# A change to a kernel

A Trainium2 kernel in raw Bass. Each change is traced through the code before it is run; then its result is given, and at the end why.

## The inputs

From the reference program:

~~~python
D_MODEL = 1024
BATCH = 1
SEQ = 512
DEPTH = 2
HEAD_DIM = 64
A_HEADS = 8
A_KV_HEADS = 2
A_GROUP = A_HEADS // A_KV_HEADS
A_WINDOW = 128
A_BLOCK = 128
A_BAND_BLOCKS = 3
B_HEADS = 8
GRID_W = 64
B_MAX_ROWS = 8
B_WIN_C = 16
B_QBLOCK_C = 16
B_KBAND_C = 32
FFN_HIDDEN = -(-8 * D_MODEL // (3 * 256)) * 256
ROPE_THETA = 10000.0
EPS = 1e-6
NEG = -1e30
A_Q_W = A_HEADS * HEAD_DIM
A_KV_W = A_KV_HEADS * HEAD_DIM
B_W = B_HEADS * HEAD_DIM
IN_WIDTHS = [A_Q_W, A_KV_W, A_KV_W, B_W, B_W, B_W, D_MODEL, D_MODEL]
IN_COLS = sum(IN_WIDTHS)
IN_SPLITS = np.cumsum(IN_WIDTHS)[:-1].tolist()
RET_HEADS = 4
RET_HEAD_DIM = 128
RET_WIDTH = RET_HEADS * RET_HEAD_DIM
RET_CHUNK = 128
ROPE_BASE = 10000.0
HGRN_HEADS = 4
HGRN_HEAD_DIM = 128
HGRN_WIDTH = HGRN_HEADS * HGRN_HEAD_DIM
HGRN_CHUNK = 32
CONV_WIDTH = 512
CONV_KERNEL = 31
N_BRANCH = 3
D_FF = 2816
FFN_CONV_KERNEL = 3
ALPHA = (2.0 * DEPTH) ** 0.25
BETA = (8.0 * DEPTH) ** -0.25
LN_EPS = 1e-5
D_IN = sum(IN_SEGMENTS)
def setup_inputs(seed=0):
    out = dict(first_inputs(seed))
    for name, value in second_inputs(seed + 1).items():
        if name != "x":
            out[name + "_2"] = value
    return out
def setup_inputs(seed=0):
    import zlib
    import numpy as np
    out = dict(_drawn_inputs(seed))
    spreads = {}
    factors = {'attn_norm_g': 2.806,
     'q_norm_a': 8.0,
     'k_norm_a': 8.0,
     'sink_a': 8.0,
     'q_norm_b': 6.513,
     'k_norm_b': 6.383,
     'conv_ln_g_2': 2.845,
     'conv_ln_b_2': 2.936}
    for name, (base, spread) in spreads.items():
        noise = np.random.default_rng([zlib.crc32(name.encode()), seed]).standard_normal(out[name].shape)
        drawn = base * np.exp(spread * noise) if base else spread * noise
        out[name] = __import__('jax').numpy.asarray(drawn.astype(out[name].dtype))
    for name, factor in factors.items():
        out[name] = (out[name] * factor).astype(out[name].dtype)
    return out
~~~

## The kernel

This version passes the check below. Parts that the changes do not touch are left out, as marked.

~~~python
import numpy as np
import concourse.bass as bass
from concourse import mybir
P = 128
SEQ = 512
TT = SEQ // P
D = 1024
DC = D // P
DEPTH = 2
PANEL = 2048
RAW_SLOTS = 2
SPLIT_SLOTS = 2
EPS1 = 1e-6
EPS2 = 1e-5
NEG = -1e30
ALPHA = (2.0 * DEPTH) ** 0.25
FFN_CHUNKS = 22
FFN_PARTS = ((0, 8), (8, 8), (16, 6))
A_HEADS = 8
REL_ROW, REL_ROWS, REL_PAD = 31, 15, 16
CONV_K = 31
LEVELS = (1, 2, 4, 8, 16, 32, 64)
# ... lines 23 to 25 left out
ALU = mybir.AluOpType
ACT = mybir.ActivationFunctionType
# ... lines 28 to 30 left out
def offsets(widths):
    out, at = {}, 0
    for k, w in widths.items():
        out[k] = at
        at += w
    return out, at
# ... lines 37 to 40 left out
    def __init__(self, sems, known):
        self.sems, self.known = sems, known
        self.count, self.found = {e: 0 for e in sems}, {}
    def mark(self, eng, *names):
        self.count[eng] += 1
        for name in names:
            assert name not in self.found, name
            self.found[name] = (eng, self.count[eng])
        return self.sems[eng], 1
    def after(self, *name):
        if self.known is None:
            return self.sems["pe"], 1
        eng, count = self.known[name]
        return self.sems[eng], count
class Ring:
    def __init__(self, n, first=0):
        self.n, self.first, self.i, self.owner, self.slot, self.prev = n, first, 0, {}, {}, {}
    def take(self, name):
        s = self.first + self.i % self.n
        self.i += 1
        assert name not in self.slot, name
        self.slot[name], self.prev[name] = s, self.owner.get(s)
        self.owner[s] = name
class Schedule:
    def __init__(self):
        self.items, self.loads, self.splits = [], [], []
        self.wide, self.small, self.long = Ring(3, 0), Ring(4, 3), Ring(1, 7)
        self.tmp = {}
        self.last_use = {}
        self.planned = []
        self.panels = 0
    def add(self, *item):
        self.items.append(item)
    def split_ahead(self, upto):
        while len(self.splits) < min(upto, len(self.planned)):
            src, words = self.planned[len(self.splits)]
            self.splits.append(self.panels)
            self.panels += 1
            self.loads.append(("w", src, words, len(self.splits) - 1))
            self.add("split", len(self.splits) - 1, words)
    def bias(self, l, h):
        self.loads.append(("bias", (l, h), 0, None))
    def raw(self, src, name):
        self.loads.append(("ada", src, PANEL, name))
        self.panels += 1
        return self.panels - 1
    def product(self, n, nk, width, cols, rhs, k_outer=False, gap=None):
        self.split_ahead(n + SPLIT_SLOTS)
        for _, job in cols:
# ... lines 90 to 102 left out
        for i, (cc, job) in enumerate(cols):
            for k0 in range(0, nk, 4):
                def piece(i=i, cc=cc, job=job, k0=k0):
                    if i == 0 and k0 == 0:
                        self.split_ahead(n + SPLIT_SLOTS)
                    if k0 == 0:
                        self.wide.take(job)
                    self.add("mm", n, width, [(k, cc, job) for k in range(k0, min(nk, k0 + 4))], nk, rhs)
                    if then and k0 + 4 >= nk:
                        then(job)
                yield piece
    def temp(self, ring, n, name):
        self.tmp.setdefault(ring, Ring(n)).take(name)
    def bank(self, job):
        return next(r.slot[job] for r in (self.wide, self.small, self.long) if job in r.slot)
    def before(self, name):
        return next(r.prev[name] for r in (self.wide, self.small, self.long, *self.tmp.values()) if name in r.slot)
def plan_panels(s, per_layer, narrow):
    for l in range(DEPTH):
        for i in range(per_layer):
            s.planned.append((l * per_layer + i, narrow.get(i, PANEL)))
PANELS1, PANELS2, ADA_PANELS = 63, 76, 24
NARROW_WORDS = FFN_PARTS[-1][1] * 256
PROJ_WORDS = 4 * 256
def rms_sum(s, l, w, c):
    if c == 0:
        s.small.take(("ss", l, w))
    s.temp("sq", 2, ("sq", l, w, c))
    s.add("ssq", l, w, c)
def rms_apply(s, l, w):
    s.temp("rs", 2, ("rs", l, w))
    s.add("rstd", l, w)
    for k in range(DC):
        s.temp("hf", 2, ("hf", l, w, k))
        s.add("h", l, w, k)
# ... lines 138 to 147 left out
        def evacuate(c):
            if c == 5 or c >= 14:
                s.temp("vf", 2, ("vf", l, c))
            else:
                s.temp("sq", 2, ("sq", l, c))
                s.temp("qn", 4, ("qn", l, c))
            s.add("evz", l, c)
# ... lines 155 to 183 left out
        def gap(pieces=1):
            for _ in range(pieces):
                if todo:
                    todo.pop(0)()
        def ada_panel():
            if ada[0] < ADA_PANELS:
                job = ("ada", l, ada[0])
                idx = s.raw(l * ADA_PANELS + ada[0], job)
                s.wide.take(job)
                s.add("ada", l, ada[0], idx)
                s.add("evada", l, ada[0])
                ada[0] += 1
        lag = []
        for p in range(3, 9):
            def then(job):
                evacuate(job[2])
                lag.append(job[2])
                if len(lag) > 2:
                    finish(lag.pop(0))
# ... lines 203 to 257 left out
    def gated(job):
        s.temp("sg", 2, ("sg", l, br, job[3]))
        s.add("evgate", l, br, job[3])
    def mixed(job):
        c = job[3]
        if br == 0:
            s.temp("ym", 8, ("ym", l, c))
        else:
            s.temp("mt", 2, ("mt", l, br, c))
        s.add("evmix", l, br, c)
# ... lines 268 to 297 left out
def out_stages(s, n, l, summed):
    for p in range(4):
        s.product(n, 8, 256, [(j, ("out", l, 2 * p + j)) for j in range(2)], ("M", l), k_outer=(p == 0))
        n += 1
        for c in (2 * p, 2 * p + 1):
            s.add("evout", l, c)
        for c in (2 * p - 2, 2 * p - 1):
            if c >= 0:
                summed(c)
    summed(6)
    summed(7)
    return n
# ... lines 310 to 373 left out
        def gap():
            if conv:
                run(conv.pop(0))
            if chain:
                run(chain.pop(0))
        def finish(branch, h):
            while any(it[2:4] == (branch, h) for it in chain):
                run(chain.pop(0))
# ... lines 382 to 428 left out
def mean_sum(s, l, w, c):
    if c == 0:
        s.small.take(("mn", l, w))
    s.add("lnsum", l, w, c)
def layer_norm_stages(s, l, w, after):
    s.small.take(("ss", l, w))
    for k in range(DC):
        s.temp("sq", 2, ("sq", l, w, k))
        s.add("lnc", l, w, k)
    s.temp("rs", 2, ("rs", l, w))
    s.add("rstd", l, w)
    for k in range(DC):
        s.add("lnx", l, w, k)
        if after:
            s.temp("hf", 2, ("hf", *after, k))
            s.add("h", *after, k)
def psum_banks(nc, tag):
    return [nc.psum_tensor(f"bank{b}_{tag}", [P, 512], F32) for b in range(8)]
class Map:
    def __init__(self, nc, tag, at, end):
        self.nc, self.tag, self.at, self.end = nc, tag, at, end
    def put(self, name, shape, dtype=F32):
        words = int(np.prod(shape[1:]))
        t = self.nc.alloc_sbuf_tensor_at(f"{name}_{self.tag}", shape, dtype, offset=self.at)
        self.at += (words * 4 + 31) // 32 * 32
        assert self.at <= self.end, (name, self.at, self.end)
        return t
    def region(self, nbytes):
        r = Map(self.nc, self.tag, self.at, self.at + nbytes)
        self.at += nbytes
        assert self.at <= self.end, (self.at, self.end)
        return r
    def again(self, start, end):
        return Map(self.nc, self.tag, start, end)
def perm_out(ap):
    return ap.rearrange("p (c r) -> p r c", r=8)
def token_tiles(t):
    if t == 0:
        return (1, 0), 384
    if t == TT - 1:
        return (3, 2), 0
    return (t - 1, t, t + 1), 128
SC_AT = (0, 256, 640, 1024)
class Common:
    def __init__(self, nc, tag, s, steps, keep, mem, landed):
        self.nc, self.tag, self.s, self.steps, self.keep, self.landed = nc, tag, s, steps, keep, landed
        self.raw = [mem.put(f"raw{i}", [P, PANEL]) for i in range(RAW_SLOTS)]
        self.whi = [mem.put(f"whi{i}", [P, PANEL], R32) for i in range(SPLIT_SLOTS)]
        self.wlo = [mem.put(f"wlo{i}", [P, PANEL], R32) for i in range(SPLIT_SLOTS)]
        self.Hhi = mem.put("Hhi", [P, DC, SEQ], R32)
        self.Hlo = mem.put("Hlo", [P, DC, SEQ], R32)
    def reuse(self, eng, name):
        prev = self.s.before(name)
        if prev is not None:
            eng.wait_ge(*self.steps.after("free", prev))
    def wait_landed(self, eng, i):
        eng.wait_ge(self.landed[i % RAW_SLOTS], 16 * (i // RAW_SLOTS + 1))
    def load_panels(self, sp, weights, ada, load_bias=None):
        panels = []
        for kind, src, words, who in self.s.loads:
            if kind == "bias":
                load_bias(*src)
                continue
# ... lines 492 to 498 left out
    def split_hi(self, act, n, words):
        i = self.s.splits[n]
        self.wait_landed(act, i)
        if n >= SPLIT_SLOTS:
            act.wait_ge(*self.steps.after(*self.s.last_use[n - SPLIT_SLOTS]))
        self.nc.scalar.activation(self.whi[n % SPLIT_SLOTS][:, 0:words], self.raw[i % RAW_SLOTS][:, 0:words],
                                  ACT.Copy).then_inc(*self.steps.mark("act", ("whi", n)))
    def split_lo(self, dve, n, words):
        i = self.s.splits[n]
        dve.wait_ge(*self.steps.after("whi", n))
        self.nc.vector.tensor_tensor(self.wlo[n % SPLIT_SLOTS][:, 0:words], self.raw[i % RAW_SLOTS][:, 0:words],
                                     self.whi[n % SPLIT_SLOTS][:, 0:words].bitcast(F32),
                                     ALU.subtract).then_inc(*self.steps.mark("dve", ("wlo", n)))
    def products(self, pe, seen, n, width, pieces, nk, rhs):
        slot = n % SPLIT_SLOTS
        whi = self.whi[slot][:, 0:PANEL].rearrange("p (k n) -> p k n", n=width)
        wlo = self.wlo[slot][:, 0:PANEL].rearrange("p (k n) -> p k n", n=width)
        if ("w", n) not in seen:
            seen.add(("w", n))
            pe.wait_ge(*self.steps.after("whi", n))
            pe.wait_ge(*self.steps.after("wlo", n))
        for k, cc, job in pieces:
            xhi, xlo, ready = self.operand(rhs, k)
            if k == 0:
                self.reuse(pe, job)
            if ready not in seen:
                seen.add(ready)
                pe.wait_ge(*self.steps.after(*ready))
# ... lines 527 to 533 left out
    def operand(self, rhs, k):
        if rhs[0] == "H":
            return self.Hhi[:, k], self.Hlo[:, k], ("h",) + rhs[1:] + (k,)
        if rhs[0] == "Y":
            c = 4 * rhs[2] + k
            return self.Uhi[:, c], self.Ulo[:, c], ("y", rhs[1], c, "split")
        if rhs[0] == "M":
            return self.Mhi[:, k], self.Mlo[:, k], ("m", rhs[1], k)
        return self.Uhi[:, k], self.Ulo[:, k], ("u", rhs[1], FFN_PARTS[rhs[2]][0] + k)
    def out_of(self, job):
        return self.bank[self.s.bank(job)]
    def slot(self, ring, name):
        return self.s.tmp[ring].slot[name]
    def root(self, act, dve, job, rs, scale, eps):
        nc, steps = self.nc, self.steps
        tile = self.rs[self.slot("rs", rs)][:]
        if act is not None:
            self.reuse(act, rs)
            act.wait_ge(*steps.after(*job))
            nc.scalar.activation(tile, self.out_of(job)[:], ACT.Sqrt, bias=self.keep.eps[eps][:, 0:1],
                                 scale=scale).then_inc(*steps.mark("act", ("root",) + rs, ("free", job)))
        if dve is not None:
            dve.wait_ge(*steps.after("root", *rs))
            nc.vector.reciprocal(tile, tile).then_inc(*steps.mark("dve", ("recip",) + rs))
        return tile
def gate_stage(k, act, l, br, c):
    s, steps = k.s, k.steps
    job, sg = ("gate", l, br, c), ("sg", l, br, c)
    act.wait_ge(*steps.after(*job))
    k.reuse(act, sg)
    k.nc.scalar.activation(k.sg[k.slot("sg", sg)][:], k.out_of(job)[:], ACT.Sigmoid)\
        .then_inc(*steps.mark("act", sg, ("free", job)))
def mix_stage(k, eng, which, l, br, last, c):
    nc, steps = k.nc, k.steps
    job, sg, ym, mt = ("yp", l, br, c), ("sg", l, br, c), ("ym", l, c), ("mt", l, br, c)
# ... lines 569 to 586 left out
def split_stage(k, eng, which, src, hi, lo, ready, name, frees):
    nc, steps = k.nc, k.steps
    if which == "act":
        eng.wait_ge(*steps.after(*ready))
        nc.scalar.activation(hi, src, ACT.Copy).then_inc(*steps.mark("act", ("hi",) + name))
    if which == "pool":
        eng.wait_ge(*steps.after("hi", *name))
        nc.gpsimd.tensor_tensor(lo, src, hi.bitcast(F32), ALU.subtract)\
            .then_inc(*steps.mark("pool", name, ("free", frees)))
def build_tables(nc, dve, act, steps, name, pos_i, inv, tmp, cos, sin, known_pos):
    TWO_PI = 2.0 * np.pi
# ... lines 598 to 600 left out
    MAGIC = 12582912.0
    ang, n, r = tmp
    if dve is not None:
        dve.wait_ge(*known_pos)
        nc.vector.tensor_copy(n, pos_i).then_inc(*steps.mark("dve", (name, "pos")))
# ... lines 606 to 637 left out
    def __init__(self, nc, mem):
        self.X = mem.put("X", [P, DC, SEQ])
        self.mod = mem.put("mod", [P, DEPTH, 48])
        self.ident = mem.put("ident", [P, P])
        self.ones = mem.put("ones", [P, P])
        self.eps = {EPS1: mem.put("eps1", [P, 1]), EPS2: mem.put("eps2", [P, 1])}
def rms_square(k, act, l, w, c):
    steps = k.steps
    sq = ("sq", l, w, c)
    k.reuse(act, sq)
    if l > 0 or w == "ffn":
        act.wait_ge(*steps.after("x", l, w, c))
    k.nc.scalar.activation(k.sq[k.slot("sq", sq)][:], k.keep.X[:, c], ACT.Square).then_inc(*steps.mark("act", sq))
def square_sum(k, pe, l, w, c):
    steps = k.steps
    sq, job = ("sq", l, w, c), ("ss", l, w)
    if c == 0:
        k.reuse(pe, job)
    pe.wait_ge(*steps.after(*sq))
    names = [("free", sq)] + ([job] if c == DC - 1 else [])
    k.nc.tensor.matmul(k.out_of(job)[:], k.keep.ones[:], k.sq[k.slot("sq", sq)][:], start=(c == 0), stop=(c == DC - 1),
                       skip_group_check=True).then_inc(*steps.mark("pe", *names))
def block_one(nc, io, known, banks=None):
    from contextlib import ExitStack
    s = schedule_one()
    with ExitStack() as ctx:
        def sem(name):
            return ctx.enter_context(nc.semaphore(name + "_1"))
        sems = {e: sem(e + "_steps") for e in ("pe", "act", "dve", "pool")}
        steps = Steps(sems, known)
# ... lines 668 to 671 left out
        keep = io["keep"]
# ... lines 673 to 686 left out
        QA, KD, VA = mem.put("QA", [P, 4, SEQ]), mem.put("KD", [P, 2, SEQ]), mem.put("VA", [P, TT, P])
# ... lines 688 to 691 left out
        QB, KB, VB = mem.put("QB", [P, 4, SEQ]), mem.put("KB", [P, 4, SEQ]), mem.put("VB", [P, TT, 4 * P])
# ... lines 693 to 698 left out
        def shared(name, start, count):
            m = mem.again(start, start + count * SEQ * 4)
            return [m.put(f"{name}{i}", [P, SEQ]) for i in range(count)]
# ... lines 702 to 705 left out
        k.rs = shared("rs", bm_at, 2)
# ... lines 707 to 715 left out
        after, mark, slot, reuse = steps.after, steps.mark, k.slot, k.reuse
        X = keep.X
# ... lines 718 to 722 left out
        def vcol(l, name, c=0):
            j = V1[name] + c
            return vec[:, l, j:j + 1]
        def ktile(t):
            return slice(t * P, (t + 1) * P)
        def evacuate_pt(eng, l, h, t):
            n = len(token_tiles(t)[0]) * P
            name = ("pt", l, h, t)
            eng.wait_ge(*after("tp", l, h, t))
            reuse(eng, name)
            dst, src = pt[slot("pt", name)][:, 0:n], k.out_of(("tp", l, h, t))[:, 0:n]
            if t % 2 == 1:
                nc.scalar.activation(dst, src, ACT.Copy).then_inc(*mark("act", name, ("free", ("tp", l, h, t))))
            else:
                nc.vector.tensor_copy(dst, src).then_inc(*mark("dve", name, ("free", ("tp", l, h, t))))
        block = ctx.enter_context(nc.Block())
        @block.sync
        def _(sp):
            def load_bias(l, h):
                reuse(sp, ("bias", l, h))
                base = REL_PAD + (l * 8 + h - A_HEADS) * REL_ROWS * REL_ROW + 7 * REL_ROW - 16
                for r in range(8):
                    src = bass.AP(tensor=d["rel"].tensor, offset=base - REL_ROW * r,
                                  ap=[[1, 16], [REL_ROW, 8], [1, 48]])
                    sp.dma_start(rel[h % 2][r:P:8], src).then_inc(bias_landed[h % 2], 16)
            for dst, src in ((X[:], d["x"]), (keep.ones[:], d["ones"]), (vec[:], d["vec1"]),
                             (keep.eps[EPS1][:], d["eps1"])):
                sp.dma_start(dst, src).then_inc(const_landed, 16)
            k.load_panels(sp, d["w1"], d["wada"], load_bias)
# ... lines 752 to 782 left out
        def _(act):
            rest = ((keep.ident[:], d["ident"]), (bd64[:], d["bd64"]), (rot64[:], d["rot64"]), (condr[:], d["c"]),
                    (bada[:], d["bada"]), (maskA[:], d["maskA"]), (maskB[:], d["maskB"]), (invt[:], d["inv64"]),
                    (keep.eps[EPS2][:], d["eps2"]), (pos_i[:], d["pos1"].partition_broadcast(P)))
            assert len(rest) == NREST
            for dst, src in rest:
                act.dma_start(dst, src).then_inc(rest_landed, 16)
            act.wait_ge(const_landed, 16 * NCONST1)
            for kind, *a in s.items:
                if kind == "tables":
                    act.wait_ge(rest_landed, 16 * NREST)
                    nc.scalar.activation(cond[:], condr[:], ACT.Sigmoid).then_inc(*mark("act", ("condsig",)))
                    build_tables(nc, None, act, steps, "tab1", None, None, [t[:] for t in tab_tmp], cos[:], sin[:], None)
                elif kind == "split":
                    k.split_hi(act, *a)
                elif kind == "ssq":
                    rms_square(k, act, *a)
                elif kind == "rstd":
                    l, w = a
                    k.root(act, None, ("ss", l, w), ("rs", l, w), 1.0 / D, EPS1)
                elif kind == "h":
                    l, w, c = a
                    split_stage(k, act, "act", hf[slot("hf", ("hf", l, w, c))][:], k.Hhi[:, c], k.Hlo[:, c],
                                ("hf", l, w, c), ("h", l, w, c), None)
                elif kind == "evz":
                    l, c = a
                    z = k.out_of(("z", l, c))[:]
                    act.wait_ge(*after("z", l, c))
                    if c == 5 or c >= 14:
# ... lines 812 to 822 left out
                        g = vcol(l, "q_a")
                    elif c == 4:
                        g = vcol(l, "k_a")
                    else:
                        g = vcol(l, "q_b" if c < 10 else "k_b")
                    nc.scalar.activation(qn[slot("qn", ("qn", l, c))][:], z, ACT.Identity, scale=g)\
                        .then_inc(*mark("act", ("qn", l, c), ("free", ("z", l, c))))
                elif kind == "ss":
                    l, c = a
                    k.root(act, None, ("ss", l, c), ("rs", l, c), 1.0 / 64, EPS1)
                elif kind == "soft":
                    l, h = a
                    act.wait_ge(*after("nm", l, h))
                    if h >= 2:
                        act.wait_ge(*after("rec", l, h - 2))
                    if h < A_HEADS:
                        nc.scalar.activation(es[:, h % 2], nm[:, h % 2], ACT.Exp, bias=vcol(l, "sink", h))\
                            .then_inc(*mark("act", ("es", l, h)))
                    for t in range(TT):
                        n = len(token_tiles(t)[0]) * P
                        p = sc[slot("sc", ("sc", l, h))][:, SC_AT[t]:SC_AT[t] + n]
                        nc.scalar.activation(p, p, ACT.Exp, bias=nm[:, h % 2, t:t + 1],
                                             accum_out=den[:, h % 2, t:t + 1]).then_inc(*mark("act", ("exp", l, h, t)))
                elif kind == "tp" and a[2] % 2 == 1:
# ... lines 847 to 872 left out
        def _(dve):
            dve.wait_ge(const_landed, 16 * NCONST1)
            for kind, *a in s.items:
                if kind == "tables":
                    build_tables(nc, dve, None, steps, "tab1", pos_i[:], invt[:, 0:1], [t[:] for t in tab_tmp], cos[:],
                                 sin[:], (rest_landed, 16 * NREST))
                    dve.wait_ge(*after("condsig"))
                    nc.vector.tensor_tensor(cond[:], cond[:], condr[:], ALU.mult).then_inc(*mark("dve", ("cond",)))
                elif kind == "split":
                    k.split_lo(dve, *a)
                elif kind == "rstd":
                    l, w = a
                    k.root(None, dve, ("ss", l, w), ("rs", l, w), 1.0 / D, EPS1)
                elif kind == "h":
                    l, w, c = a
                    reuse(dve, ("hf", l, w, c))
                    if c == 0:
                        dve.wait_ge(*after("recip", "rs", l, w))
                    names = [("hf", l, w, c)] + ([("free", ("rs", l, w))] if c == DC - 1 else [])
                    nc.vector.scalar_tensor_tensor(
                        out=hf[slot("hf", ("hf", l, w, c))][:], in0=X[:, c],
                        scalar=vcol(l, "attn_g" if w == "attn" else "ffn_g", c),
                        in1=k.rs[slot("rs", ("rs", l, w))][:], op0=ALU.mult, op1=ALU.mult).then_inc(*mark("dve", *names))
                elif kind == "ss":
                    l, c = a
                    k.root(None, dve, ("ss", l, c), ("rs", l, c), 1.0 / 64, EPS1)
                elif kind == "scale":
                    l, c = a
                    dst = (QB if c < 10 else KB)[:, (c - 6) % 4]
                    dve.wait_ge(*after("recip", "rs", l, c))
                    r3 = "p (r c) -> p r c"
                    nc.vector.tensor_tensor(perm_out(dst), qn[slot("qn", ("qn", l, c))][:].rearrange(r3, r=8),
                                            k.rs[slot("rs", ("rs", l, c))][:].rearrange(r3, r=8), ALU.mult)\
                        .then_inc(*mark("dve", ("qk", l, c), ("free", ("qn", l, c)), ("free", ("rs", l, c))))
                elif kind == "rope":
# ... lines 908 to 911 left out
                    reuse(dve, ("t2", l, c))
                    dve.wait_ge(*after("rot", l, c))
                    nc.vector.tensor_tensor(v, k.out_of(("rot", l, c))[:], sin[:], ALU.mult)\
                        .then_inc(*mark("dve", ("t2", l, c), ("free", ("rot", l, c))))
                    dve.wait_ge(*after("t1", l, c))
                    dve.wait_ge(*after("t2", l, c))
                    nc.vector.tensor_tensor(v, u, v, ALU.add)\
                        .then_inc(*mark("dve", ("t12", l, c), ("free", ("t1", l, c)), ("free", ("qn", l, c))))
                    dve.wait_ge(*after("t12", l, c))
                    if c < 4:
                        nc.vector.tensor_tensor(QA[:, c], v, r, ALU.mult)\
                            .then_inc(*mark("dve", ("qk", l, c), ("free", ("rs", l, c)), ("free", ("t2", l, c))))
                    else:
                        for i, (g, half) in enumerate(((0, 0), (0, 1), (1, 0), (1, 1))):
                            src = slice(64 * g, 64 * g + 64)
                            names = [("qk", l, c), ("free", ("rs", l, c)), ("free", ("t2", l, c))] if i == 3 else [("kd", l, i)]
                            nc.vector.tensor_tensor(KD[64 * half:64 * half + 64, g], v[src], r[src], ALU.mult)\
                                .then_inc(*mark("dve", *names))
                elif kind == "vt":
# ... lines 931 to 933 left out
                    nc.vector.tensor_copy(dst, k.out_of(("vt", l, c))[:].rearrange("p (t n) -> p t n", t=TT))\
                        .then_inc(*mark("dve", ("v", l, c), ("free", ("vt", l, c))))
                elif kind == "bias":
                    l, h = a
                    b = bm[slot("bm", ("bm", l, h))]
                    dve.wait_ge(bias_landed[h % 2], 16 * 8 * (l * 4 + (h - A_HEADS) // 2 + 1))
                    reuse(dve, ("bm", l, h))
                    for i, (lo, nk, at) in enumerate(((0, 48, P), (16, 16, 0), (16, 16, 4 * P))):
                        names = [("bm", l, h), ("free", ("bias", l, h))] if i == 2 else [("bmp", l, h, i)]
                        v3 = "p (c r) -> p c r"
                        nc.vector.scalar_tensor_tensor(
# ... lines 945 to 974 left out
                elif kind == "soft2":
# ... lines 976 to 979 left out
                    if h < A_HEADS:
# ... lines 981 to 983 left out
                        dve.wait_ge(*after("den", l, h))
                    nc.vector.reciprocal(rec[:, h % 2], den[:, h % 2]).then_inc(*mark("dve", ("rec", l, h)))
                elif kind == "tp" and a[2] % 2 == 0:
                    evacuate_pt(dve, *a)
# ... lines 988 to 1037 left out
        def _(pe):
            pe.wait_ge(const_landed, 16 * NCONST1)
            seen = set()
            for kind, *a in s.items:
# ... lines 1042 to 1047 left out
                elif kind == "ss":
# ... lines 1049 to 1051 left out
                    nc.tensor.matmul(k.out_of(("ss", l, c))[:], bd64[:], k.sq[slot("sq", ("sq", l, c))][:],
                                     start=True, stop=True).then_inc(*mark("pe", ("ss", l, c), ("free", ("sq", l, c))))
                elif kind == "rope":
                    l, c = a
# ... lines 1056 to 1122 left out
def block_two(nc, io, known):
    from contextlib import ExitStack
    s = schedule_two()
    with ExitStack() as ctx:
        def sem(name):
            return ctx.enter_context(nc.semaphore(name + "_2"))
        sems = {e: sem(e + "_steps") for e in ("pe", "act", "dve", "pool")}
        steps = Steps(sems, known)
        landed = [sem(f"panel_landed{i}") for i in range(RAW_SLOTS)]
        const_landed, table_landed, out_landed = sem("const_landed"), sem("table_landed"), sem("out_landed")
        mem, keep, d, end = io["mem"]("b2"), io["keep"], io["dram"], io["end"]
# ... lines 1134 to 1148 left out
        RQ, RK, VV, GG = ([mem.put(f"{n}{i}", [P, SEQ]) for i in range(2)] for n in ("RQ", "RK", "VV", "GG"))
        FT = [mem.put(f"FT{i}", [P, SEQ]) for i in range(2)]
        AT = mem.put("AT", [P, 1280])
        ON = mem.put("ON", [P, SEQ])
# ... lines 1153 to 1155 left out
        k.rs = [mem.put(f"rs{i}", [P, SEQ]) for i in range(2)]
# ... lines 1157 to 1162 left out
        TL = mem.again(um.at - SEQ * 4, um.at).put("TL", [P, SEQ])
        hf = [mem.again(ulow + i * SEQ * 4, ulow + (i + 1) * SEQ * 4).put(f"hf{i}", [P, SEQ]) for i in range(2)]
        PAD = CONV_K - 1
# ... lines 1166 to 1179 left out
        after, mark, slot, reuse = steps.after, steps.mark, k.slot, k.reuse
# ... lines 1181 to 1184 left out
        def buf(name):
            return ring[name[0]][slot(name[0], name)][:]
        def vcol(l, name, c=0):
            j = V2[name] + c
            return vec[:, l, j:j + 1]
        def modcol(l, j):
            return keep.mod[:, l, j:j + 1]
        def tile(t, n=1):
            return slice(t * P, (t + n) * P)
        def halves(ap, L):
            return ap.rearrange("p (b two l) -> p b two l", two=2, l=L)
# ... lines 1196 to 1199 left out
        def totals(l, h, L):
            return buf(("FT", l, "h", h)) if L == 1 else TL[:, tl_at[L]:tl_at[L] + SEQ // L]
        def at_col(j):
            return (0, 512, 896, 1152)[j]
        block = ctx.enter_context(nc.Block())
        @block.sync
        def _(sp):
            loads = [(rot128[:], d["rot128"]), (vec[:], d["vec2"]), (invt[:], d["inv128"]),
                     (pos_i[:], d["pos2"].partition_broadcast(P)), (decay[:], d["decay"])]
            assert len(loads) == NCONST2
            for dst, src in loads:
                sp.dma_start(dst, src).then_inc(const_landed, 16)
            k.load_panels(sp, d["w2"], None)
            for c in range(DC):
                sp.wait_ge(*after("xn", DEPTH - 1, "ffn", c))
                sp.dma_start(d["out"][:, c], X[:, c]).then_inc(out_landed, 16)
            sp.wait_ge(out_landed, 16 * DC)
        @block.gpsimd
        def _(pool):
            for kind, *a in s.items:
# ... lines 1220 to 1230 left out
                elif kind == "rrot":
# ... lines 1232 to 1236 left out
                    ng.tensor_tensor(buf(("t1", l, b, h, t)), buf(("qf", l, t, h)), cos[:], ALU.mult)\
                        .then_inc(*mark("pool", ("t1", l, b, h, t)))
                elif kind == "oss":
                    l, b, h = a
                    c = h + (4 if b == "h" else 0)
# ... lines 1242 to 1255 left out
        def _(act):
            act.wait_ge(const_landed, 16 * NCONST2)
            act.wait_ge(*after("lbdiff"))
            act_e.activation(lb[:, 1], lb[:, 1], ACT.Sigmoid).then_inc(*mark("act", ("lb1",)))
            act_e.activation(oml[:, 1], oml[:, 1], ACT.Sigmoid, scale=-1.0).then_inc(*mark("act", ("oml1",)))
            build_tables(nc, None, act, steps, "tab2", None, None, [t[:] for t in tab_tmp], cos[:], sin[:], None)
            for kind, *a in s.items:
# ... lines 1263 to 1268 left out
                elif kind == "evp":
# ... lines 1270 to 1279 left out
                    else:
# ... lines 1281 to 1283 left out
                        if t == "gf":
                            reuse(act, ("st", l, "gk", i))
                            act_e.activation(buf(("st", l, "gk", i)), z, ACT.Sigmoid, scale=-1.0)\
                                .then_inc(*mark("act", ("st", l, "gk", i), ("free", job)))
                elif kind in ("rpv", "hpv"):
# ... lines 1289 to 1297 left out
                            .then_inc(*mark("act", ("sq", l, b, h), ("free", job)))
                elif kind == "omean":
                    l, b, h = a
                    act.wait_ge(*after("oc", l, b, h))
                    reuse(act, ("sq", l, b, h))
                    act_e.activation(buf(("sq", l, b, h)), ON[:], ACT.Square).then_inc(*mark("act", ("sq", l, b, h)))
                elif kind == "oss":
                    l, b, h = a
                    c = h + (4 if b == "h" else 0)
                    k.root(act, None, ("oss", l, b, h), ("rs", l, b, h), 1.0 / P, EPS2)
                    split_stage(k, act, "act", ON[:], k.Uhi[:, c], k.Ulo[:, c], ("on3", l, b, h),
                                ("y", l, c, "split"), None)
                elif kind == "css":
                    l = a[0]
                    for c in range(4):
                        act.wait_ge(*after("cc", l, c))
                        reuse(act, ("sq", l, "c", c))
                        act_e.activation(buf(("sq", l, "c", c)), acc[:, c], ACT.Square)\
                            .then_inc(*mark("act", ("sq", l, "c", c)))
                    k.root(act, None, ("css", l), ("rs", l), 1.0 / SEQ, EPS2)
                elif kind == "cfin":
                    l, c = a
                    act.wait_ge(*after("cf2", l, c))
                    reuse(act, ("st", l, "cfin", c))
                    act_e.activation(buf(("st", l, "cfin", c)), acc[:, c], ACT.Sigmoid)\
                        .then_inc(*mark("act", ("st", l, "cfin", c)))
                    split_stage(k, act, "act", acc[:, c], k.Uhi[:, 8 + c], k.Ulo[:, 8 + c], ("cf3", l, c),
                                ("y", l, 8 + c, "split"), None)
                elif kind == "evgate":
# ... lines 1327 to 1330 left out
                elif kind == "evmix":
                    mix_stage(k, act, "act", a[0], a[1], 2, a[2])
                elif kind == "lnc":
                    l, w, c = a
                    reuse(act, ("sq", l, w, c))
                    act.wait_ge(*after("xc", l, w, c))
                    act_e.activation(buf(("sq", l, w, c)), X[:, c], ACT.Square).then_inc(*mark("act", ("sq", l, w, c)))
                elif kind == "rstd":
                    l, w = a
                    k.root(act, None, ("ss", l, w), ("rs", l, w), 1.0 / D, EPS2)
                elif kind == "evfg" or kind == "evfu":
                    l, c = a[0], a[-1]
                    job, dst, ch = (("fg", l, c), ("fa", l, c), c) if kind == "evfg" else (("fu", l, c), ("fw", l, c), 22 + c)
                    act.wait_ge(*after(*job))
                    reuse(act, dst)
                    act_e.activation(buf(dst), k.out_of(job)[:], ACT.Identity, bias=vcol(l, "fconv_b", ch),
                                     scale=vcol(l, "fconv_w", 3 * ch + 2)).then_inc(*mark("act", dst))
                    if kind == "evfg":
                        act.wait_ge(*after("ft", l, "fa", c, 0))
# ... lines 1350 to 1356 left out
        def _(dve):
# ... lines 1358 to 1367 left out
            for kind, *a in s.items:
# ... lines 1369 to 1422 left out
                                nv.scalar_tensor_tensor(out=acc[:, c], in0=src, scalar=w, in1=acc[:, c], op0=ALU.mult,
                                                        op1=ALU.add).then_inc(*mark("dve", ("cv", l, c, tap)))
                elif kind == "cmean":
                    l = a[0]
                    dve.wait_ge(*after("cmean", l))
                    for c in range(4):
                        names = [("cc", l, c)] + ([("free", ("cmean", l))] if c == 3 else [])
                        nv.scalar_tensor_tensor(out=acc[:, c], in0=k.out_of(("cmean", l))[:], scalar=-1.0 / SEQ,
                                                in1=acc[:, c], op0=ALU.mult, op1=ALU.add).then_inc(*mark("dve", *names))
                elif kind == "css":
                    k.root(None, dve, ("css", a[0]), ("rs", a[0]), 1.0 / SEQ, EPS2)
                elif kind == "cfin":
                    l, c = a
                    dve.wait_ge(*after("recip", "rs", l))
                    names = [("cf1", l, c)] + ([("free", ("rs", l))] if c == 3 else [])
                    nv.tensor_tensor(acc[:, c], acc[:, c], buf(("rs", l)), ALU.mult).then_inc(*mark("dve", *names))
                    dve.wait_ge(*after("cf1", l, c))
                    nv.tensor_scalar(acc[:, c], acc[:, c], vcol(l, "conv_g", c), vcol(l, "conv_beta", c), ALU.mult, ALU.add)\
                        .then_inc(*mark("dve", ("cf2", l, c)))
                    dve.wait_ge(*after("st", l, "cfin", c))
# ... lines 1443 to 1483 left out
                elif kind == "oss":
                    l, b, h = a
                    rs = ("rs", l, b, h)
                    if b == "h":
                        dve.wait_ge(*after("on", l, b, h))
                    dve.wait_ge(*after("GG", l, b, h))
                    dve.wait_ge(*after("oss", l, b, h))
                    nv.scalar_tensor_tensor(out=ON[:], in0=ON[:], scalar=vcol(l, "ret_g" if b == "r" else "hgrn_g", h),
                                            in1=buf(("GG", l, b, h)), op0=ALU.mult, op1=ALU.mult)\
                        .then_inc(*mark("dve", ("on2", l, b, h), ("free", ("GG", l, b, h))))
                    k.root(None, dve, ("oss", l, b, h), rs, 1.0 / P, EPS2)
                    dve.wait_ge(*after("on2", l, b, h))
                    dve.wait_ge(*after("recip", *rs))
                    nv.tensor_tensor(ON[:], ON[:], buf(rs), ALU.mult)\
                        .then_inc(*mark("dve", ("on3", l, b, h), ("free", rs)))
                elif kind == "level" or kind == "cross":
                    l, b, h, i = a
                    job = (kind, l, b, h, i)
                    q, kk = buf(("RQ", l, b, h)), buf(("RK", l, b, h))
                    out = k.out_of(job)[:]
                    dve.wait_ge(*after(*job))
                    if kind == "level" and i == 0:
                        reuse(dve, ("at", l, b, h))
                        v = "p (t n) -> p t n"
                        nv.tensor_tensor(AT[:, 0:SEQ].rearrange(v, t=TT), out.rearrange(v, t=TT),
                                         keep.ident[:].unsqueeze(1).to_broadcast([P, TT, P]), ALU.mult)\
                            .then_inc(*mark("dve", ("al", l, h, 0), ("free", job)))
                        dve.wait_ge(*after("FT", l, b, h))
                        nv.tensor_tensor(q, q, buf(("FT", l, b, h)), ALU.mult).then_inc(*mark("dve", ("lv", l, h, 1)))
                        continue
                    if kind == "level":
                        L = LEVELS[i - 1]
# ... lines 1516 to 1523 left out
                    else:
                        L = (128, 256)[i]
# ... lines 1526 to 1564 left out
                        .then_inc(*mark("dve", ("x", l, w, c) if last else ("xp", l, part, c), ("free", job)))
                elif kind == "lnc":
                    l, w, c = a
                    job = ("mn", l, w)
                    if c == 0:
                        dve.wait_ge(*after(*job))
                    names = [("xc", l, w, c)] + ([("free", job)] if c == DC - 1 else [])
                    nv.scalar_tensor_tensor(out=X[:, c], in0=k.out_of(job)[:], scalar=-1.0 / D, in1=X[:, c],
                                            op0=ALU.mult, op1=ALU.add).then_inc(*mark("dve", *names))
                elif kind == "rstd":
                    l, w = a
                    k.root(None, dve, ("ss", l, w), ("rs", l, w), 1.0 / D, EPS2)
                elif kind == "lnx":
                    l, w, c = a
                    ln = "ln1" if w == "mix" else "ln2"
                    if c == 0:
                        dve.wait_ge(*after("recip", "rs", l, w))
                    names = [("xr", l, w, c)] + ([("free", ("rs", l, w))] if c == DC - 1 else [])
                    nv.tensor_tensor(X[:, c], X[:, c], buf(("rs", l, w)), ALU.mult).then_inc(*mark("dve", *names))
                    dve.wait_ge(*after("xr", l, w, c))
                    nv.tensor_scalar(X[:, c], X[:, c], vcol(l, ln + "_g", c), vcol(l, ln + "_b", c), ALU.mult, ALU.add)\
# ... lines 1586 to 1608 left out
        def _(pe):
            pe.wait_ge(const_landed, 16 * NCONST2)
            seen = set()
            for kind, *a in s.items:
# ... lines 1613 to 1621 left out
                elif kind == "vt2":
# ... lines 1623 to 1626 left out
                    for t in range(TT):
                        mm = nt.transpose(k.out_of(job)[:, tile(t)], buf(v)[:, tile(t)], keep.ident[:])
                    mm.then_inc(*mark("pe", job, ("free", v)))
                elif kind == "rscore":
# ... lines 1631 to 1635 left out
                    names = [job] + ([("free", ("RQ", l, b, h)), ("free", ("RK", l, b, h))] if j == TT - 1 else [])
                    nt.matmul(k.out_of(job)[:, 0:SEQ - j * P], buf(("RK", l, b, h))[:, tile(j)],
                              buf(("RQ", l, b, h))[:, j * P:SEQ], start=True, stop=True).then_inc(*mark("pe", *names))
                elif kind == "rpv":
# ... lines 1640 to 1647 left out
                elif kind == "omean":
                    l, b, h = a
                    reuse(pe, job)
                    pe.wait_ge(*after("on", l, b, h))
                    nt.matmul(k.out_of(job)[:], keep.ones[:], ON[:], start=True, stop=True).then_inc(*mark("pe", job))
                elif kind == "oss":
                    l, b, h = a
# ... lines 1655 to 1723 left out
def constants():
# ... lines 1725 to 1727 left out
    def rotation(half):
        m = np.zeros((P, P), np.float32)
        for p in range(P):
            if p % (2 * half) < half:
                m[p + half, p] = -1.0
            else:
                m[p - half, p] = 1.0
        return m
    def inv(half):
        f = np.power(np.float32(10000.0), -np.arange(half, dtype=np.float32) / np.float32(half)).astype(np.float32)
        return np.tile(f, P // half)[:, None].copy()
# ... lines 1739 to 1755 left out
def panel(w, rows, cols):
    nk, width = (rows[1] - rows[0]) // P, P * len(cols)
    part = w[rows[0]:rows[1]].reshape(nk, P, -1, P)[:, :, list(cols)]
    out = np.zeros((P, PANEL), np.float32)
    out[:, 0:nk * width] = part.transpose(1, 0, 2, 3).reshape(P, nk * width)
    return out
def columns(v):
    return np.ascontiguousarray(v.reshape(-1, P).T)
def ffn_panels(gate_cols, up_cols, gate, up, down, out):
    for u0, nu in FFN_PARTS:
        for j in range(nu // 2):
            cs = (u0 + 2 * j, u0 + 2 * j + 1)
            out.append(panel(gate, (0, D), [c + gate_cols for c in cs]))
            out.append(panel(up, (0, D), [c + up_cols for c in cs]))
        for p in range(4):
            out.append(panel(down, (u0 * P, (u0 + nu) * P), (2 * p, 2 * p + 1)))
# ... lines 1772 to 1795 left out
    def both(v):
        return np.concatenate([v, v])[:, None]
# ... lines 1798 to 1816 left out
def declare(nc, arrays):
    d = {name: nc.dram_tensor(f"in_{name}", v.shape, mybir.dt.from_np(v.dtype), kind="ExternalInput").ap()
         for name, v in arrays.items()}
    d["out"] = nc.dram_tensor("out", (P, DC, SEQ), F32, kind="ExternalOutput").ap()
    return d
def program(nc, arrays, known):
    d = declare(nc, arrays)
    start, end = 16512, 229344
    low = Map(nc, "keep", start, end)
    keep = Keep(nc, low)
    io = dict(dram=d, keep=keep, end=end, mem=lambda tag: Map(nc, tag, low.at, end))
    found1 = block_one(nc, io, known and known[0])
    found2 = block_two(nc, io, known and known[1])
    return found1, found2
def kernel(**inputs):
    import concourse.bacc as bacc
    from concourse.bass_utils import run_bass_kernel_spmd as run
    arrays = lay_out(inputs)
    def new():
        return bacc.Bacc("TRN2", target_bir_lowering=False, num_devices=1)
    known = program(new(), arrays, None)
    nc = new()
    program(nc, arrays, known)
    r = run(nc, [{f"in_{name}": v for name, v in arrays.items()}], core_ids=[0])
    out = r.results[0]["out"]
    return out.transpose(1, 0, 2).reshape(D, SEQ).T[None]
~~~

## The check

Each version is built for the chip and then run in the instruction-level simulator with its race detector on. The run must end, and the outputs must be finite and agree with the reference within bounds. A version can fail by a data race, a semaphore race, a deadlock, NaN or inf, wrong values, a read of memory that it has not written, or a refusal by the build. The simulator fills memory that was never written with NaN and refuses most reads of bytes that still belong to an earlier tile.

## Change 1, to the kernel above

~~~diff
--- before.py
+++ after.py
@@ -544,18 +544,15 @@
         return self.bank[self.s.bank(job)]
     def slot(self, ring, name):
         return self.s.tmp[ring].slot[name]
-    def root(self, act, dve, job, rs, scale, eps):
+    def inv_root(self, act, job, rs, scale, eps):
         nc, steps = self.nc, self.steps
         tile = self.rs[self.slot("rs", rs)][:]
-        if act is not None:
-            self.reuse(act, rs)
-            act.wait_ge(*steps.after(*job))
-            nc.scalar.activation(tile, self.out_of(job)[:], ACT.Sqrt, bias=self.keep.eps[eps][:, 0:1],
-                                 scale=scale).then_inc(*steps.mark("act", ("root",) + rs, ("free", job)))
-        if dve is not None:
-            dve.wait_ge(*steps.after("root", *rs))
-            nc.vector.reciprocal(tile, tile).then_inc(*steps.mark("dve", ("recip",) + rs))
-        return tile
+        self.reuse(act, rs)
+        act.wait_ge(*steps.after(*job))
+        nc.scalar.activation(tile, self.out_of(job)[:], ACT.Ln, bias=self.keep.eps[eps][:, 0:1],
+                             scale=scale).then_inc(*steps.mark("act", ("log",) + rs, ("free", job)))
+        act.wait_ge(*steps.after("log", *rs))
+        nc.scalar.activation(tile, tile, ACT.Exp, scale=-0.5).then_inc(*steps.mark("act", ("recip",) + rs))
 def gate_stage(k, act, l, br, c):
     s, steps = k.s, k.steps
     job, sg = ("gate", l, br, c), ("sg", l, br, c)
@@ -799,7 +796,7 @@
                     rms_square(k, act, *a)
                 elif kind == "rstd":
                     l, w = a
-                    k.root(act, None, ("ss", l, w), ("rs", l, w), 1.0 / D, EPS1)
+                    k.inv_root(act, ("ss", l, w), ("rs", l, w), 1.0 / D, EPS1)
                 elif kind == "h":
                     l, w, c = a
                     split_stage(k, act, "act", hf[slot("hf", ("hf", l, w, c))][:], k.Hhi[:, c], k.Hlo[:, c],
@@ -829,7 +826,7 @@
                         .then_inc(*mark("act", ("qn", l, c), ("free", ("z", l, c))))
                 elif kind == "ss":
                     l, c = a
-                    k.root(act, None, ("ss", l, c), ("rs", l, c), 1.0 / 64, EPS1)
+                    k.inv_root(act, ("ss", l, c), ("rs", l, c), 1.0 / 64, EPS1)
                 elif kind == "soft":
                     l, h = a
                     act.wait_ge(*after("nm", l, h))
@@ -880,9 +877,6 @@
                     nc.vector.tensor_tensor(cond[:], cond[:], condr[:], ALU.mult).then_inc(*mark("dve", ("cond",)))
                 elif kind == "split":
                     k.split_lo(dve, *a)
-                elif kind == "rstd":
-                    l, w = a
-                    k.root(None, dve, ("ss", l, w), ("rs", l, w), 1.0 / D, EPS1)
                 elif kind == "h":
                     l, w, c = a
                     reuse(dve, ("hf", l, w, c))
@@ -893,9 +887,6 @@
                         out=hf[slot("hf", ("hf", l, w, c))][:], in0=X[:, c],
                         scalar=vcol(l, "attn_g" if w == "attn" else "ffn_g", c),
                         in1=k.rs[slot("rs", ("rs", l, w))][:], op0=ALU.mult, op1=ALU.mult).then_inc(*mark("dve", *names))
-                elif kind == "ss":
-                    l, c = a
-                    k.root(None, dve, ("ss", l, c), ("rs", l, c), 1.0 / 64, EPS1)
                 elif kind == "scale":
                     l, c = a
                     dst = (QB if c < 10 else KB)[:, (c - 6) % 4]
@@ -918,6 +909,7 @@
                     nc.vector.tensor_tensor(v, u, v, ALU.add)\
                         .then_inc(*mark("dve", ("t12", l, c), ("free", ("t1", l, c)), ("free", ("qn", l, c))))
                     dve.wait_ge(*after("t12", l, c))
+                    dve.wait_ge(*after("recip", "rs", l, c))
                     if c < 4:
                         nc.vector.tensor_tensor(QA[:, c], v, r, ALU.mult)\
                             .then_inc(*mark("dve", ("qk", l, c), ("free", ("rs", l, c)), ("free", ("t2", l, c))))
@@ -1304,7 +1296,7 @@
                 elif kind == "oss":
                     l, b, h = a
                     c = h + (4 if b == "h" else 0)
-                    k.root(act, None, ("oss", l, b, h), ("rs", l, b, h), 1.0 / P, EPS2)
+                    k.inv_root(act, ("oss", l, b, h), ("rs", l, b, h), 1.0 / P, EPS2)
                     split_stage(k, act, "act", ON[:], k.Uhi[:, c], k.Ulo[:, c], ("on3", l, b, h),
                                 ("y", l, c, "split"), None)
                 elif kind == "css":
@@ -1314,7 +1306,7 @@
                         reuse(act, ("sq", l, "c", c))
                         act_e.activation(buf(("sq", l, "c", c)), acc[:, c], ACT.Square)\
                             .then_inc(*mark("act", ("sq", l, "c", c)))
-                    k.root(act, None, ("css", l), ("rs", l), 1.0 / SEQ, EPS2)
+                    k.inv_root(act, ("css", l), ("rs", l), 1.0 / SEQ, EPS2)
                 elif kind == "cfin":
                     l, c = a
                     act.wait_ge(*after("cf2", l, c))
@@ -1337,7 +1329,7 @@
                     act_e.activation(buf(("sq", l, w, c)), X[:, c], ACT.Square).then_inc(*mark("act", ("sq", l, w, c)))
                 elif kind == "rstd":
                     l, w = a
-                    k.root(act, None, ("ss", l, w), ("rs", l, w), 1.0 / D, EPS2)
+                    k.inv_root(act, ("ss", l, w), ("rs", l, w), 1.0 / D, EPS2)
                 elif kind == "evfg" or kind == "evfu":
                     l, c = a[0], a[-1]
                     job, dst, ch = (("fg", l, c), ("fa", l, c), c) if kind == "evfg" else (("fu", l, c), ("fw", l, c), 22 + c)
@@ -1429,8 +1421,6 @@
                         names = [("cc", l, c)] + ([("free", ("cmean", l))] if c == 3 else [])
                         nv.scalar_tensor_tensor(out=acc[:, c], in0=k.out_of(("cmean", l))[:], scalar=-1.0 / SEQ,
                                                 in1=acc[:, c], op0=ALU.mult, op1=ALU.add).then_inc(*mark("dve", *names))
-                elif kind == "css":
-                    k.root(None, dve, ("css", a[0]), ("rs", a[0]), 1.0 / SEQ, EPS2)
                 elif kind == "cfin":
                     l, c = a
                     dve.wait_ge(*after("recip", "rs", l))
@@ -1491,7 +1481,6 @@
                     nv.scalar_tensor_tensor(out=ON[:], in0=ON[:], scalar=vcol(l, "ret_g" if b == "r" else "hgrn_g", h),
                                             in1=buf(("GG", l, b, h)), op0=ALU.mult, op1=ALU.mult)\
                         .then_inc(*mark("dve", ("on2", l, b, h), ("free", ("GG", l, b, h))))
-                    k.root(None, dve, ("oss", l, b, h), rs, 1.0 / P, EPS2)
                     dve.wait_ge(*after("on2", l, b, h))
                     dve.wait_ge(*after("recip", *rs))
                     nv.tensor_tensor(ON[:], ON[:], buf(rs), ALU.mult)\
@@ -1571,9 +1560,6 @@
                     names = [("xc", l, w, c)] + ([("free", job)] if c == DC - 1 else [])
                     nv.scalar_tensor_tensor(out=X[:, c], in0=k.out_of(job)[:], scalar=-1.0 / D, in1=X[:, c],
                                             op0=ALU.mult, op1=ALU.add).then_inc(*mark("dve", *names))
-                elif kind == "rstd":
-                    l, w = a
-                    k.root(None, dve, ("ss", l, w), ("rs", l, w), 1.0 / D, EPS2)
                 elif kind == "lnx":
                     l, w, c = a
                     ln = "ln1" if w == "mix" else "ln2"
~~~

### Trace

1. The hunks, in order.
- `root` becomes `inv_root`, ACT only. It runs Ln from the PSUM bank into the `rs` tile, marks `("log",)+rs` and frees the bank, waits on its own "log", then runs Exp with scale -0.5 in place and marks `("recip",)+rs`. The DVE reciprocal and the `return tile` go.
- Block one, ACT "rstd" and "ss": new call, scales 1/1024 and 1/64, EPS1.
- Block one, DVE "rstd" and "ss" branches: removed.
- Block one, DVE "rope": adds `dve.wait_ge(*after("recip", "rs", l, c))` after the t12 wait.
- Block two, ACT "oss", "css", "rstd": new call, EPS2.
- Block two, DVE "css", "rstd" branches and the call inside "oss": removed.
No shape, ring size, bank or SBUF address changes.

2. Arithmetic. The old value was 1/sqrt(scale*ss + eps). The new one is exp(-0.5 * ln(scale*ss + eps)), which is the same function. ACTIVATE computes func(scale*in + bias), so for D=1024 in block one the Ln argument is ss/1024 + 1e-6. It is positive because ss is a sum of squares. With ss=0 the Ln gives about -13.8 and the Exp about 1000, both finite. An fp32 rounding of a logarithm near 14 is about 1e-6 absolute; halved, it is under 1e-6 relative in the result. On silicon the Exp table can be off by up to 165 ULP in [1,2), about 2e-5 relative, by the Trainium skill's page "ScalarE: Activation LUTs"; the error of Ln is not given there. Neither suggests a gross error, but the bound of the check is not printed.

3. Operand legality. Ln reads PSUM and writes fp32 SBUF, exactly as Sqrt did, with the same `[P,1]` bias. Exp reads and writes the same SBUF tile, one element onto itself. Exp is already used in "soft", and `ACT.Sigmoid, scale=-1.0` without a bias is already built. Ln is a listed function, and a named set holds exp and ln together. The eps tiles have the same landing waits: EPS1 is in `const_landed`, and EPS2 is loaded in block one.

4. The in-place pair on ACT. Could Exp read `rs` before Ln has landed? `act.wait_ge(*steps.after("log", *rs))` sits between them, on the completion count of Ln itself. ACT reaches that wait after issuing Ln, and Ln waits on nothing later, so the wait is always satisfied. The bank is freed at Ln, its only reader. For `("rs",0,"attn")` the names are ("log","rs",0,"attn") and ("recip","rs",0,"attn"). Each rs name is taken once by its ring, so the assert in `mark` holds. "recip" now resolves to the ACT semaphore for every waiter.

5. Readers of `rs`, one at a time. What removing the DVE branches takes away is the wait on ("root",...) and the DVE self-count for "recip".
- "h": at c=0 `dve.wait_ge(*after("recip", "rs", l, w))` precedes the first read. c=1..7 follow on the same queue, and c=7 frees rs.
- "scale": waits recip, then reads qn and rs. ACT writes qn in "evz" ahead of its own "ss", so the later count covers qn. The PE "ss" product, on which Ln waits, also comes after the square.
- "cfin": waits ("recip","rs",l) for every c, c=3 frees.
- "oss": waits on2 and `recip, *rs` before ON*rs. The local `rs` is still defined and used.
- "lnx": waits at c=0, c=7 frees.

6. "rope" is the reader that had no recip wait of its own printed; its t12 wait on the DVE count used to cover the reciprocal. With Exp on ACT, t12 says nothing of Exp. The added wait stands before `if c < 4`, so it serves QA for c=0..3 and all four KD writes for c=4. That gap is filled.

7. Did "rope" use the removed "ss" wait for anything else? t2 reads the rot bank, with `after("rot", l, c)` printed, and sin. t1 is awaited by name before v = u + v. The lines that define u, v, r are left out, so whether they also hold a DVE read of qn is not visible. Four lines hold the unpacking and these definitions, and block two has its t1 on the pool engine, whose own waits would be untouched. Nothing printed shows an unguarded qn read.

8. Does any DVE instruction lose a wait on earlier DVE writes? The old recip wait was on the DVE's own count, so it also proved older DVE writes complete.
- "cfin" reads acc written by "cmean": ACT "css" waits `after("cc", l, c)` for c=0..3 before the squares, and Ln and Exp come after. The chain cc → sq → css → recip covers it. The squares' reads of acc are likewise finished before the overwrite.
- "lnx" reads X written by "lnc": ACT waits ("xc",l,w,c) for every c; the ss product sums all eight before Ln.
- "oss": on2 is awaited explicitly, and the on2 write itself waits GG, oss and, for b="h", on.
- "h" reads X: `rms_square` waits ("x",l,w,c) for l>0 or ffn. At l=0 attn, X is covered by const_landed.
- "scale" has no DVE-written input left: qn and rs are both ACT's.

9. WAR on `rs`. Ring of two: with slots 0,1,0, the third Ln has `reuse(act, rs)` waiting for the DVE's free of the first. Those frees still come from the last DVE reader. Exp follows Ln on ACT, so no second reuse is required.

10. Aliasing. `k.rs = shared("rs", bm_at, 2)` lies over the area of bm. Could Exp land over a bias map written by DVE "bm"? Each rs is read by a DVE instruction behind its recip wait, and bm writes that follow it on the DVE queue are therefore behind Exp as well. In the other direction the first ACT write, Ln, stands where Sqrt stood with the same waits, and Exp is later.

11. Deadlock. ACT gains only a self-wait. DVE's new rope wait needs ACT's "ss" of the same c, whose needs are the PE sum and the free of the rs two earlier. Old Sqrt needed the same, and DVE already had to meet it one item earlier. No edge runs from rope c back to recip c.

12. Leftover names. Five ACT calls and five DVE calls of `root` change together: rstd, ss, oss, css, rstd. No printed line names ("root",...) any longer, and none used the returned tile. Semaphore targets come from the dry run through `known`, so the counts follow the new order on their own.

13. Weighing. The riskiest new access is the rope read of r, written now by ACT's Exp; the added recip wait before `if c < 4` closes it. Next are the in-place updates of acc and X, covered through cc and xc. What remains open is a left-out line that leaned on the old DVE wait, and the numeric bound. The forecast is a pass.

Verdict before the run: it passes the check (chance of passing: 88 in 100).

### Result

The version passed the check.

## Why change 1 passed

A near version read memory that it had not written, or went out of bounds:

~~~text
RuntimeError: Attempt to read data for sbuf tensor rs1_b1_107 (id: 64) accessed memory that's uninitialized
~~~

From that version to this one:

~~~diff
--- before.py
+++ after.py
@@ -910,4 +910,5 @@
                         .then_inc(*mark("dve", ("t12", l, c), ("free", ("t1", l, c)), ("free", ("qn", l, c))))
                     dve.wait_ge(*after("t12", l, c))
+                    dve.wait_ge(*after("recip", "rs", l, c))
                     if c < 4:
                         nc.vector.tensor_tensor(QA[:, c], v, r, ALU.mult)\
~~~

The easiest place to break is the last multiply of "rope". In block one the reciprocal used to run on DVE under "ss". The rope branch printed no wait for it: `dve.wait_ge(*after("t12", l, c))` is a wait on DVE's own count, and that count also covered the earlier reciprocal.

`inv_root` makes ACT the last writer of the `rs` tile. The t12 count then says nothing about Ln or Exp. The added `dve.wait_ge(*after("recip", "rs", l, c))` names ACT's Exp and stands before `if c < 4`. It therefore guards the `QA` write and the four `KD` writes.

The near version differs by that line alone. Its message names `rs1_b1_107`, the second `rs` slot of block one, as uninitialized. The missing line stands directly before `nc.vector.tensor_tensor(QA[:, c], v, r, ALU.mult)` and the `KD` form, and the other printed readers wait for themselves, so DVE reached one of these two before ACT had first written that slot. The message names neither the instruction nor c. A later use of the slot could have read an old value or a bare logarithm (not run).

The other printed readers ("h", "scale", "cfin", "oss", "lnx") carry their own recip wait. Inside `inv_root`, the wait on "log" orders Exp after Ln. The deciding rule comes from the code: a wait on one engine's count proves nothing about another engine's write unless a chain of waits leads from that count back to the write. The message bears it out.

The trace in hindsight. The forecast was right. Step 6 decided it: it found the one printed reader without its own recip wait and said why t12 no longer serves. 

Step 7 left open the lines that define u, v and r. Step 8 relied on the unprinted PE sum of block two's "lnc", and step 11's "one item earlier" on the left-out item order. Recounted: five ACT calls and five DVE calls of `root` change, and 165 ULP is about 2e-5.

The pass settles for the simulator the open doubts about a lost wait in the left-out lines and about the numeric bound. Table error on the chip is not run.

To carry over. When the last write of a tile moves to another engine, list every reader and check that each waits on the new writer's count, above all readers that were covered only by a later count of their own engine.
